# A change to a kernel

A Trainium2 kernel in Tile. Each change is traced through the code before it is run; then its result is given, and at the end why.

## The inputs

From the reference program:

~~~python
D_MODEL = 2048
BATCH = 1
SEQ = 1024
DEPTH = 1
N_MIXERS = 4
MIX_WIDTH = D_MODEL
RMS_EPS = 1e-6
NEG_INF = -1e30
S5_GROUP = 16
S5_GROUPS = MIX_WIDTH // S5_GROUP
S5_STATE = 64
S5_DT_MIN = 1e-3
S5_DT_MAX = 1e-1
DIFF_HEADS = 16
DIFF_HEAD_DIM = MIX_WIDTH // (2 * DIFF_HEADS)
Q_BLOCK = 128
MOBA_HEADS = 16
MOBA_HEAD_DIM = MIX_WIDTH // MOBA_HEADS
MOBA_BLOCK = 256
MOBA_TOPK = 3
MOBA_Q_CHUNK = 16
SWA_Q_HEADS = 32
SWA_KV_HEADS = 4
SWA_HEAD_DIM = MIX_WIDTH // SWA_Q_HEADS
SWA_WINDOW = 128
kernel_name = 'hybrid_s5_diff_moba_swa_trunk'
_drawn_inputs = setup_inputs
def setup_inputs(seed: int = 0) -> dict:
    key = jax.random.key(seed)
    ks = jax.random.split(key, 32)
    f32 = jnp.float32
    d, e = D_MODEL, MIX_WIDTH
    n_a, n_b, n_c, n_d = (_n_layers_of(0), _n_layers_of(1), _n_layers_of(2), _n_layers_of(3))
    g, p, c = S5_GROUPS, S5_STATE, S5_GROUP
    def nrm(k, shape, scale):
        return jax.random.normal(k, shape, f32) * scale
    swa_cols = SWA_Q_HEADS * SWA_HEAD_DIM + 2 * SWA_KV_HEADS * SWA_HEAD_DIM + e
    n_idx = jnp.arange(p, dtype=f32)
    return {
        'x': nrm(ks[0], (BATCH, SEQ, d), 1.0),
        'pre_norm': 1.0 + nrm(ks[1], (DEPTH, d), 0.02),
        'post_norm': 1.0 + nrm(ks[2], (DEPTH, d), 0.02),
        's5_w_in': nrm(ks[3], (n_a, d, 2 * e), d ** -0.5),
        's5_a_re': -0.5 + nrm(ks[4], (n_a, g, p), 0.01),
        's5_a_im': math.pi * n_idx + nrm(ks[5], (n_a, g, p), 0.01),
        's5_log_dt': jax.random.uniform(ks[6], (n_a, g), f32, math.log(S5_DT_MIN), math.log(S5_DT_MAX)),
        's5_b_re': nrm(ks[7], (n_a, g, p, c), (2 * c) ** -0.5),
        's5_b_im': nrm(ks[8], (n_a, g, p, c), (2 * c) ** -0.5),
        's5_c_re': nrm(ks[9], (n_a, g, c, p), 0.5),
        's5_c_im': nrm(ks[10], (n_a, g, c, p), 0.5),
        's5_d': nrm(ks[11], (n_a, e), 1.0),
        's5_w_glu': nrm(ks[12], (n_a, e, e), e ** -0.5),
        's5_b_glu': nrm(ks[13], (n_a, e), 0.01),
        's5_w_out': nrm(ks[14], (n_a, e, d), e ** -0.5),
        'diff_w_in': nrm(ks[15], (n_b, d, 4 * e), d ** -0.5),
        'diff_lq1': nrm(ks[16], (n_b, DIFF_HEAD_DIM), 0.1),
        'diff_lk1': nrm(ks[17], (n_b, DIFF_HEAD_DIM), 0.1),
        'diff_lq2': nrm(ks[18], (n_b, DIFF_HEAD_DIM), 0.1),
        'diff_lk2': nrm(ks[19], (n_b, DIFF_HEAD_DIM), 0.1),
        'diff_subln': 1.0 + nrm(ks[20], (n_b, 2 * DIFF_HEAD_DIM), 0.02),
        'diff_w_out': nrm(ks[21], (n_b, e, d), e ** -0.5),
        'moba_w_in': nrm(ks[22], (n_c, d, 4 * e), d ** -0.5),
        'moba_w_out': nrm(ks[23], (n_c, e, d), e ** -0.5),
        'swa_w_in': nrm(ks[24], (n_d, d, swa_cols), d ** -0.5),
        'swa_sinks': nrm(ks[25], (n_d, SWA_Q_HEADS), 0.5),
        'swa_w_out': nrm(ks[26], (n_d, e, d), e ** -0.5),
    }
def setup_inputs(seed=0):
    import zlib
    import numpy as np
    out = dict(_drawn_inputs(seed))
    spreads = {}
    factors = {'post_norm': 3.904, 's5_a_re': 8.0, 's5_b_glu': 8.0}
    for name, (base, spread) in spreads.items():
        noise = np.random.default_rng([zlib.crc32(name.encode()), seed]).standard_normal(out[name].shape)
        drawn = base * np.exp(spread * noise) if base else spread * noise
        out[name] = jnp.asarray(drawn.astype(out[name].dtype))
    for name, factor in factors.items():
        out[name] = (out[name] * factor).astype(out[name].dtype)
    return out
~~~

## The kernel

This version passes the check below. Parts that the changes do not touch are left out, as marked.

~~~python
import math
from collections import deque
from contextlib import ExitStack
import concourse.bass as bass
import concourse.tile as tile
from concourse import mybir
from concourse._compat import with_exitstack
F32 = mybir.dt.float32
F32R = mybir.dt.float32r
I32 = mybir.dt.int32
AF = mybir.ActivationFunctionType
OP = mybir.AluOpType
AX = mybir.AxisListType
EPS = 1e-6
NS = 8
NK = 128
GC = 16
# ... lines 18 to 33 left out
    op(v.tensor_scalar, r, n, -0.693359375, None, op0=OP.mult)
    op(v.tensor_tensor, r, r, xc, op=OP.add)
    op(v.tensor_scalar, p, n, 2.12194440e-4, None, op0=OP.mult)
    op(v.tensor_tensor, r, r, p, op=OP.add)
    _poly(op, v, p, r, [1.9875691500e-4, 1.3981999507e-3, 8.3334519073e-3, 4.1665795894e-2,
                        1.6666665459e-1, 5.0000001201e-1])
    op(v.tensor_tensor, p, p, r, op=OP.mult)
    op(v.tensor_tensor, p, p, r, op=OP.mult)
    op(v.tensor_tensor, p, p, r, op=OP.add)
    op(v.tensor_scalar, p, p, 1.0, None, op0=OP.add)
    op(v.tensor_scalar, e, n, 127.0, 2.0 ** 23, op0=OP.add, op1=OP.mult)
    op(v.tensor_tensor, out, p, e.bitcast(F32), op=OP.mult)
def _rsqrt(nc, pool, dst, var, tag, n=1, k=1.0, meanwhile=None):
    v = nc.vector
    r = pool.tile([128, n], F32, name=tag + "_r")
    t = pool.tile([128, n], F32, name=tag + "_t")
    nc.scalar.activation(r, var, AF.Sqrt)
    if meanwhile is not None:
        meanwhile()
    v.reciprocal(r, r)
    v.tensor_tensor(t, r, r, op=OP.mult)
    v.tensor_tensor(t, t, var, op=OP.mult)
    v.tensor_scalar(t, t, -0.5 * k, 1.5 * k, op0=OP.mult, op1=OP.add)
    v.tensor_tensor(dst, r, t, op=OP.mult)
@with_exitstack
def s5_trunk_kernel(ctx: ExitStack, tc: tile.TileContext, x, pre_norm, post_norm, w_in, a_re, a_im,
                    log_dt, b_re, b_im, c_re, c_im, d_skip, w_glu, b_glu, w_out, out):
    nc = tc.nc
    v, act, pe = nc.vector, nc.scalar, nc.tensor
    D = x.shape[2]
    KT = D // 128
    G = D // GC
    HB = G // 4
    E2 = 2 * D
    x, out = x[0], out[0]
    w_in, w_glu, w_out = w_in[0], w_glu[0], w_out[0]
    consts = ctx.enter_context(tc.tile_pool(name="consts", bufs=1))
    actp = ctx.enter_context(tc.tile_pool(name="acts", bufs=4 * KT))
    wp = ctx.enter_context(tc.tile_pool(name="weights", bufs=3))
    ev = ctx.enter_context(tc.tile_pool(name="evac", bufs=3))
    ps = ctx.enter_context(tc.tile_pool(name="psum", bufs=4, space=bass.MemoryType.PSUM))
    dram = ctx.enter_context(tc.tile_pool(name="scratch", bufs=1, space=bass.MemoryType.DRAM))
# ... lines 76 to 119 stand in the diff
            hv = h.rearrange("p (j c g) -> p j c g", j=4, c=GC)
            lv = l.rearrange("p (j c g) -> p j c g", j=4, c=GC)
        act.activation(hv, rv, AF.Copy)
        v.tensor_tensor(lv, rv, hv.bitcast(F32), op=OP.subtract)
        hi_t[i], lo_t[i] = h, l
    ident = consts.tile([128, 128], F32)
    kio = consts.tile([128, 128], F32)
    cmask = consts.tile([128, GC], F32)
    sgn = consts.tile([128, 1], F32)
    hpi = consts.tile([128, 1], F32)
    nc.gpsimd.iota(kio, pattern=[[1, 128]], base=0, channel_multiplier=-1,
                   allow_small_or_imprecise_dtypes=True)
    v.tensor_scalar(ident, kio, 0.0, None, op0=OP.is_equal)
    nc.gpsimd.iota(kio, pattern=[[1, 128]], base=0, channel_multiplier=0,
                   allow_small_or_imprecise_dtypes=True)
    v.tensor_tensor(cmask, ident[:, 0:16], ident[:, 32:48], op=OP.add)
    v.tensor_tensor(cmask, cmask, ident[:, 64:80], op=OP.add)
    v.tensor_tensor(cmask, cmask, ident[:, 96:112], op=OP.add)
    v.memset(sgn[0:64], 1.0)
    v.memset(sgn[64:128], -1.0)
    v.memset(hpi, math.pi / 2)
    gain = consts.tile([128, KT], F32)
    bhalf = consts.tile([128, KT], F32)
    dcol = consts.tile([128, HB], F32)
    tab2 = consts.tile([128, 3, G // 2], F32)
    tab_d = dram.tile([128, HB, 264], F32, name="tab_d")
    pw_d = dram.tile([8, G, 2, NP], F32, name="pw_d")
    bb_d = dram.tile([GC, G, 2, NP], F32, name="bb_d")
# ... lines 148 to 153 stand in the diff
    NQ = KT // 4
    p0 = ExitStack()
    keep = p0.enter_context(tc.tile_pool(name="keep", bufs=1))
    p0s = ExitStack()
    sm = p0s.enter_context(tc.tile_pool(name="small", bufs=1))
    ldt = sm.tile([G, 1], F32, name="ldt")
    lr = sm.tile([G, NP], F32, name="lr")
    li = sm.tile([G, NP], F32, name="li")
    gtmp = sm.tile([2 * KT, 128], F32, name="gtmp")
    dtmp = sm.tile([HB, 4, 32], F32, name="dtmp")
    rstd = sm.tile([128, NS], F32, name="rstd")
    var = sm.tile([128, NS], F32, name="var")
    ssq = sm.tile([128, NS, NQ], F32, name="ssq")
    act.activation(rstd[:, 0:1], hpi, AF.Sqrt)
    nc.gpsimd.dma_start(gtmp[:KT], pre_norm[0].rearrange("(k p) -> k p", p=128))
    nc.gpsimd.dma_start(gtmp[KT:], b_glu[0].rearrange("(k p) -> k p", p=128))
    v.memset(dtmp, 0.0)
    nc.gpsimd.dma_start(dtmp[:, :, :GC], d_skip[0].rearrange("(h j c) -> h j c", j=4, c=GC))
    hT = {}
    dg = {}
    xa = {}
    for s in range(4):
        for c in range(NQ):
            t = actp.tile([128, 512], F32, name="act")
            nc.sync.dma_start(t, xk[s][:, c * 512:(c + 1) * 512])
            xa[s, c] = t
    load_piece(0)
    for t, src in ((ldt, log_dt.rearrange("a g -> g a")), (lr, a_re[0]), (li, a_im[0])):
        nc.sync.dma_start(t, src)
    load_piece(1)
    load_piece(2)
    load_piece(3)
    for half in range(2):
        for kt in range(KT):
            hT[kt, half] = (actp.tile([128, 512], F32R, name="act"), actp.tile([128, 512], F32R, name="act"))
    p0x = ExitStack()
    xp = p0x.enter_context(tc.tile_pool(name="xload", bufs=4))
    def load_x(s):
        t = xp.tile([128, D], F32, name="x_t")
        nc.sync.dma_start(t, xk[s])
        for c in range(NQ):
            xa[s, c] = t[:, c * 512:(c + 1) * 512]
    sqa = ev.tile([128, 512], F32, name="ev_t", bufs=2)
    sqv = ev.tile([128, 512], F32, name="ev")
    dga = ev.tile([128, 512], F32, name="ev")
    def sq_x(s, c):
        if c % 2 == 0:
            act.activation(sqa, xa[s, c], AF.Square, accum_out=ssq[:, s, c:c + 1])
        else:
            v.scalar_tensor_tensor(sqv, xa[s, c], 1.0, xa[s, c], op0=OP.mult, op1=OP.mult,
                                   accum_out=ssq[:, s, c:c + 1])
    def rstd_x(s0, n):
        c = slice(s0, s0 + n)
        v.tensor_reduce(var[:, c], ssq[:, c], axis=AX.X, op=OP.add)
        v.tensor_scalar(var[:, c], var[:, c], 1.0 / D, EPS, op0=OP.mult, op1=OP.add)
        _rsqrt(nc, sm, rstd[:, c], var[:, c], "xr%d" % n, n)
# ... lines 210 to 212 left out
    def scale_x(s, c):
        if (s + c) % 2 == 0:
            act.activation(xa[s, c], xa[s, c], AF.Copy, scale=rstd[:, s:s + 1])
        else:
            v.tensor_scalar(xa[s, c], xa[s, c], rstd[:, s:s + 1], None, op0=OP.mult)
    def trans_x(half, kt, bk=None, js=(0, 1, 2, 3)):
        if kt >= KT:
            return
        pb = bank("s") if bk is None else bk
        c, o = divmod(kt * 128, 512)
        for j in js:
            po, xi = pb[:, j * 128:(j + 1) * 128], xa[4 * half + j, c][:, o:o + 128]
            if half == 0:
# ... lines 226 to 228 left out
        if js[-1] < 3:
            return pb
        h, l = hT[kt, half]
        act.activation(h, pb, AF.Copy, scale=gain[:, kt:kt + 1])
        v.scalar_tensor_tensor(l, pb, gain[:, kt:kt + 1], h.bitcast(F32), op0=OP.mult, op1=OP.subtract)
    ops = deque()
    def chain(lst):
        def op(f, *a, **k):
            lst.append(lambda: f(*a, **k))
        return op
    gp = nc.gpsimd
    def small(name):
        return sm.tile([G, NP], F32, name=name)
    def merge(a, b):
        while a or b:
            for q in (a, b):
                if q:
                    ops.append(q.popleft())
    op = chain(ops)
    den, t4 = small("den"), small("t4")
    op(gp.tensor_tensor, den, lr, lr, op=OP.mult)
    op(gp.tensor_tensor, t4, li, li, op=OP.mult)
    op(gp.tensor_tensor, den, den, t4, op=OP.add)
# ... lines 252 to 254 left out
    op(gp.tensor_scalar, th, li, dt, None, op0=OP.mult)
    op(gp.tensor_scalar, lrdt, lr, dt, None, op0=OP.mult)
    qa, qb = deque(), deque()
# ... lines 258 to 263 left out
    op(gp.tensor_tensor, r_, r_, th, op=OP.add)
    for c in (-4.837512969970703125e-4, -7.54978995489188e-8):
        op(gp.tensor_scalar, z_, n_, c, None, op0=OP.mult)
        op(gp.tensor_tensor, r_, r_, z_, op=OP.add)
    op(gp.tensor_tensor, z_, r_, r_, op=OP.mult)
    sn, cs = small("sn"), keep.tile([G, NP], F32, name="cs")
    _poly(op, gp, sn, z_, [-1.9515295891e-4, 8.3321608736e-3, -1.6666654611e-1])
    op(gp.tensor_tensor, sn, sn, z_, op=OP.mult)
    op(gp.tensor_tensor, sn, sn, r_, op=OP.mult)
    op(gp.tensor_tensor, sn, sn, r_, op=OP.add)
# ... lines 274 to 276 left out
    op(gp.tensor_tensor, cs, cs, z_, op=OP.mult)
    op(gp.tensor_scalar, cs, cs, -0.5, None, op0=OP.add)
    op(gp.tensor_tensor, cs, cs, z_, op=OP.mult)
    op(gp.tensor_scalar, cs, cs, 1.0, None, op0=OP.add)
    op = chain(qb)
    m_, am, cq, sq_ = small("m_"), small("am"), small("cq"), keep.tile([G, NP], F32, name="sq_")
    op(gp.tensor_scalar, m_, n_, 0.25, MAGIC, op0=OP.mult, op1=OP.add)
    op(gp.tensor_scalar, m_, m_, -MAGIC, None, op0=OP.add)
    op(gp.tensor_scalar, m_, m_, -4.0, None, op0=OP.mult)
    op(gp.tensor_tensor, m_, m_, n_, op=OP.add)
    op(gp.tensor_scalar, am, m_, 0.0, 2.0, op0=OP.is_gt, op1=OP.mult)
    op(gp.tensor_scalar, am, am, -1.0, None, op0=OP.add)
    op(gp.tensor_tensor, am, am, m_, op=OP.mult)
    op(gp.tensor_scalar, cq, am, -1.0, 1.0, op0=OP.mult, op1=OP.add)
    op(gp.tensor_scalar, sq_, am, -1.0, 2.0, op0=OP.mult, op1=OP.add)
    op(gp.tensor_tensor, sq_, sq_, m_, op=OP.mult)
# ... lines 293 to 303 left out
    op(gp.tensor_tensor, ta[:, 0], ta[:, 0], tb[:, 0], op=OP.subtract)
# ... lines 305 to 310 left out
    op(gp.tensor_tensor, t3, am1, lr, op=OP.mult)
    op(gp.tensor_tensor, t4, ab_i, li, op=OP.mult)
    op(gp.tensor_tensor, t3, t3, t4, op=OP.add)
    op(gp.tensor_tensor, t4, am1, li, op=OP.mult)
    op(gp.tensor_tensor, fr, t3, den, op=OP.mult)
    op(gp.tensor_tensor, t3, ab_i, lr, op=OP.mult)
    op(gp.tensor_tensor, t3, t3, t4, op=OP.subtract)
    op(gp.tensor_tensor, fi, t3, den, op=OP.mult)
    ch = keep.tile([G, 3, NP], F32, name="ch")
    tau = sn
    op(gp.tensor_tensor, am, mag, mag, op=OP.mult)
    op(gp.tensor_scalar, tau, r_, 4.0 / math.pi, None, op0=OP.mult)
    op(gp.tensor_tensor, am, am, am, op=OP.mult)
    op(gp.tensor_scalar, m_, tau, MAGIC, -MAGIC, op0=OP.add, op1=OP.add)
    op(gp.tensor_tensor, ch[:, 0], am, am, op=OP.mult)
    op(gp.tensor_tensor, tau, tau, m_, op=OP.subtract)
    op(gp.tensor_scalar, ch[:, 1], tau, 96.0, -96.0, op0=OP.add, op1=OP.add)
    op(gp.tensor_tensor, ch[:, 2], tau, ch[:, 1], op=OP.subtract)
# ... lines 329 to 331 left out
    for lo_, n in ((1, 1), (2, 2), (4, 4)):
        sa = slice(1, 1 + n)
        so = slice(1 + lo_, 1 + lo_ + n)
# ... lines 335 to 338 left out
        op(gp.tensor_tensor, pr[:, so], ta[:, :n], tb[:, :n], op=OP.subtract)
# ... lines 340 to 343 left out
    def params(n):
        for _ in range(n):
            if ops:
                ops.popleft()()
# ... lines 348 to 354 left out
    def vec_rest():
        pb = bank("s")
        pe.transpose(pb[:, :2 * KT], bperm, ident[:2 * KT, :2 * KT])
        v.tensor_scalar(bhalf, pb[:, KT:2 * KT], 0.5, None, op0=OP.mult)
# ... lines 359 to 362 left out
    def prep():
        while not x_done:
            yield
        p0x.close()
        p0s.close()
        p1 = ExitStack()
        big = p1.enter_context(tc.tile_pool(name="prep", bufs=1))
        craw = big.tile([G, GC, 2, NP], F32, name="tabA")
        brw = big.tile([G, 2, NP, GC], F32, name="tabB")
# ... lines 372 to 386 left out
        for f, p in enumerate((pr, pi)):
            po = pst[:, :, f].rearrange("p h g t -> p t h g")
            for t0 in range(0, 9, 4):
# ... lines 390 to 394 left out
                act.activation(po[:NP, t0:t0 + nt], pv, AF.Copy)
# ... lines 396 to 398 left out
        def transposed(src, st, scale):
            o = st.rearrange("p h g c -> p c h g")
            for c0 in range(0, GC, 4):
                pb = bank("s")
                for j in range(4):
                    pe.transpose(pb[:, j * G:(j + 1) * G], src(c0 + j), ident[:G, :G])
                pv = pb[:, :4 * G].rearrange("p (c h g) -> p c h g", c=4, g=4)
                act.activation(o[:, c0:c0 + 4], pv, AF.Copy, scale=scale)
                yield pv, slice(c0, c0 + 4)
        for _ in range(YA):
            yield
        st = big.tile([128, HB, 2, 4, GC], F32, name="st12")
# ... lines 411 to 416 left out
        bb = big.tile([G, GC, 2, NP], F32, name="tabA")
# ... lines 418 to 420 left out
        for c0 in (0, 8):
            sl = slice(c0, c0 + 8)
            for o, a, b, op in ((0, 0, 1, OP.subtract), (1, 1, 0, OP.add)):
                t1 = ev.tile([128, 512], F32, name="ev_t", bufs=2).rearrange("g (c p) -> g c p", c=8)[:G]
                t2 = ev.tile([128, 512], F32, name="ev").rearrange("g (c p) -> g c p", c=8)[:G]
# ... lines 426 to 431 left out
        st = big.tile([128, HB, 4, GC], F32, name="st3")
        for _ in range(YB):
            yield
        for _ in transposed(lambda c: bb[:, c].rearrange("g a p -> g (a p)"), st, 1.0):
            yield
        nc.gpsimd.dma_start(tab_d[:, :, 128:192], st.rearrange("p h g c -> p h (g c)"))
        zpad = ev.tile([128, 128], F32, name="ev_t", bufs=2)
# ... lines 439 to 441 left out
        p1.close()
        p0.close()
        yield
    s5s = ExitStack()
    s5 = None
    S_b = []
    def s5_begin():
        nonlocal s5
        s5 = s5s.enter_context(tc.tile_pool(name="s5", bufs=1))
        t = s5.tile([128, 4, NK], F32, name="S")
        v.memset(t, 0.0)
        S_b.append(t)
    C0 = math.sqrt(2.0 / math.pi)
    rot = [128, 2, 2, NK]
    def s5_steps(h):
        st = {}
        blk, o = divmod(h, 2)
        def tab():
            st["t"] = s5.tile([128, 264], F32, name="tab", bufs=2)
            nc.sync.dma_start(st["t"], tab_d[:, h])
        def tab_in():
# ... lines 463 to 466 left out
            nc.sync.dma_start(st["P"].rearrange("p g f n -> p (g f n)"),
                              bass.AP(tensor=a.tensor, offset=a.offset, ap=[[n, 8], [0, GC], [1, 512]]))
            a = bb_d[0, 4 * h]
            nc.sync.dma_start(st["B"].rearrange("p g f n -> p (g f n)"),
                              bass.AP(tensor=a.tensor, offset=a.offset, ap=[[0, 8], [n, GC], [1, 512]]))
        def out_coef(part):
            t = st["t"]
            def cf(i):
                return t[:, 192 + 36 * i:228 + 36 * i].rearrange("p (g t) -> p g t", g=4)[:, :, :, None] \
                    .to_broadcast([128, 4, 9, GC])
            def fld(f):
                return t[:, 64 * f:64 * f + 64].rearrange("p (g c) -> p g c", g=4)[:, :, None, :] \
                    .to_broadcast([128, 4, 9, GC])
            if part == 0:
                st["Q"] = s5.tile([128, 4, 9, GC], F32, name="Q", bufs=2)
                v.tensor_tensor(st["Q"], cf(0), fld(0), op=OP.mult)
            elif part == 1:
                st["tmp"] = s5.tile([128, 4, 9, GC], F32, name="otmp")
# ... lines 485 to 487 left out
        def in_coef(part):
# ... lines 489 to 493 left out
            elif part == 1:
                st["wb"] = s5.tile(shp, F32, name="rotsb")
                v.tensor_tensor(st["wb"], P[:, :, 1:2].to_broadcast(shp), B, op=OP.mult)
            else:
                W = st["W1"] = s5.tile([128, 4, 2, NP], F32, name="W1", bufs=2)
                v.tensor_tensor(W[:, :, 0], st["wa"][:, :, 0], st["wb"][:, :, 1], op=OP.subtract)
                v.tensor_tensor(W[:, :, 1], st["wa"][:, :, 1], st["wb"][:, :, 0], op=OP.add)
        def phase(i):
# ... lines 502 to 505 left out
            if i < 2:
# ... lines 507 to 510 left out
                v.scalar_tensor_tensor(w[:, i], kio, f1, m[:, i], op0=OP.mult, op1=OP.subtract)
# ... lines 512 to 515 left out
        def sincos():
            w, m = st["w"], st["m"]
            c = s5.tile([128, 2, NK], F32, name="cos", bufs=2)
            s = s5.tile([128, 2, NK], F32, name="sin", bufs=2)
            act.activation(w, w, AF.Abs)
            act.activation(m, m, AF.Abs)
            act.activation(c, w, AF.Sin, bias=hpi, scale=-2.0 * math.pi)
            act.activation(s, m, AF.Sin, bias=hpi, scale=-2.0 * math.pi)
# ... lines 524 to 531 left out
        def evac():
            hs = st["hs"] = s5.tile([128, 128], F32, name="H")
            act.activation(hs[:, GC:], st["Hp"][:, GC:128], AF.Copy)
            v.scalar_tensor_tensor(hs[:, :GC], cmask, dcol[:, h:h + 1], st["Hp"][:, :GC], op0=OP.mult, op1=OP.add)
            hp = hp_d[h % NHP]
            nc.gpsimd.dma_start(hp[:, 1], hs)
            t = st["T"] = s5.tile([128, 4, 128], F32, name="T", bufs=2)
            for g in range(4):
                a = hp[32 * g:32 * g + GC].rearrange("c a b -> c (a b)")
                nc.gpsimd.dma_start(t[:, g], bass.AP(tensor=a.tensor, offset=a.offset + 16,
                                                     ap=[[16, 8], [256, 16], [1, 128]]))
        def load_u():
            st["U"] = s5.tile([128, 4, NK], F32, name="U", bufs=2)
# ... lines 545 to 554 left out
        def times(src, which):
            st["A" if which == "cb" else "B"] = s5.tile(rot, F32, name="rot" + which)
            v.tensor_tensor(st["A" if which == "cb" else "B"], st[src], st[which], op=OP.mult)
        def unrot():
            V = st["V"] = s5.tile(rot, F32, name="rotV")
            v.tensor_tensor(V[:, 0], st["A"][:, 0], st["B"][:, 1], op=OP.add)
            v.tensor_tensor(V[:, 1], st["A"][:, 1], st["B"][:, 0], op=OP.subtract)
        def scan():
            X = st["X"] = s5.tile(rot, F32, name="rotX")
            for i in range(2):
                r8 = tab2[:, 0, 2 * h + i:2 * h + i + 1].to_broadcast([128, NK])
                for hh in range(2):
                    v.tensor_tensor_scan(X[:, hh, i], r8, st["V"][:, hh, i], 0.0, op0=OP.mult, op1=OP.add)
        def state(par):
            S = S_b[0].rearrange("p (i a) k -> p a i k", a=2)
            n = NK - 1
            sl = slice(64 * par, 64 * par + 64)
            A, B = st["A"], st["B"]
            v.tensor_tensor(S[0:64, par, :, 1:], A[sl, 0, :, :n], B[sl, 1, :, :n], op=OP.subtract)
            v.tensor_tensor(S[64:128, par, :, 1:], A[sl, 1, :, :n], B[sl, 0, :, :n], op=OP.add)
# ... lines 575 to 581 left out
        def gelu(i):
            y = st["y"]
            if i == 0:
                t = st["gt"] = s5.tile([128, 512], F32, name="gel_t")
                act.activation(t, y, AF.Square)
                act.activation(t, t, AF.Copy, scale=C0 * 0.044715, bias=C0)
            elif i == 1:
                v.tensor_tensor(st["gt"], st["gt"], y, op=OP.mult)
            elif i == 2:
                act.activation(st["gt"], st["gt"], AF.Tanh)
            else:
                g = s5.tile([128, 512], F32, name="gel_g", bufs=2)
                v.scalar_tensor_tensor(g, st["gt"], 1.0, y, op0=OP.add, op1=OP.mult)
                nc.gpsimd.dma_start(g_d[blk].rearrange("s c g k -> (s c) g k")[:, 4 * o:4 * o + 4],
                                    g.rearrange("p (g k) -> p g k", g=4))
        return [(0, tab, ()), (1, tab_in, ()), (8, in_coef, (0,)), (9, in_coef, (1,)), (10, in_coef, (2,)),
                (12, phase, (0,)), (13, phase, (1,)), (14, phase, (2,)),
                (15, out_coef, (0,)), (16, out_coef, (1,)), (17, out_coef, (2,)), (18, sincos, ()),
                (22, build, ()), (26, evac, ()), (34, load_u, ()), (44, chunk_in, ()),
                (48, times, ("pv", "cb")), (49, times, ("pv", "sb")), (50, unrot, ()), (51, scan, ()),
                (52, times, ("X", "cb")), (53, times, ("X", "sb")), (54, state, (0,)), (55, state, (1,)),
                (62, output, ()), (65, gelu, (0,)), (67, gelu, (1,)), (68, gelu, (2,)), (70, gelu, (3,))]
    TICK = 26
    thunks = {}
    def at(slot, f, *a):
        thunks.setdefault(slot, []).append((f, a))
    def plan(start):
        at(start, s5_begin)
        for h in range(HB):
            for off, f, a in s5_steps(h):
                at(start + TICK * h + off, f, *a)
    slot = [0]
    bg = [prep()]
    def advance(n):
        for _ in range(n):
            if bg[0] is not None and slot[0] >= BG0:
                if next(bg[0], 0) == 0:
                    bg[0] = None
                    plan(slot[0] + 14)
            for f, a in thunks.pop(slot[0], []):
                f(*a)
            slot[0] += 1
    def flush():
        while bg[0] is not None or thunks:
            advance(1)
    BG0, YA, YB = KT, 6, 7
    PI = [0]
    LA, SA = 4, 2
    def begin_piece():
        i = PI[0]
        PI[0] += 1
        load_piece(i + LA)
# ... lines 634 to 650 stand in the diff
        if t < KT:
            o = ev.tile([128, 4, NK], F32, name="ev")
            act.activation(o[:, ::-1], p.rearrange("p (s k) -> p s k", s=4), AF.Copy)
            dst = u_d[t].rearrange("s c g k -> (c g) s k")[:, 4 * (1 - h):4 * (1 - h) + 4]
            nc.sync.dma_start(dst, o)
        elif i == 0:
            w = evw[h] = ev.tile([128, 512], F32, name="ev_t", bufs=2)
            act.activation(w, p, AF.Tanh, scale=0.5)
        else:
            o = ev.tile([128, 512], F32, name="ev")
            v.scalar_tensor_tensor(o, evw[h], 1.0, p, op0=OP.add, op1=OP.mult)
            (nc.sync if t < 2 * KT - 2 else nc.gpsimd).dma_start(z_d[t - KT][h], o)
    for s in range(2):
        for c in range(NQ):
            sq_x(s, c)
    rstd_x(0, 2)
    diag_x(0)
    diag_x(1)
    vec_gain()
    NE = min(7, KT)
    pp0 = {0: bank("d")}
    first = [trans_x(0, k, None if k < 4 else bank("d"), (0, 1)) for k in range(NE)]
    for s in (2, 3):
        for c in range(NQ):
            sq_x(s, c)
        rstd_x(s, 1)
        diag_x(s)
        if s == 3:
            split_piece(0)
        for k in range(NE):
            trans_x(0, k, first[k], (s,))
    split_piece(1)
    v.tensor_copy(bperm.rearrange("k (c g) -> k c g", c=GC), gtmp.rearrange("k (g c) -> k c g", c=GC))
    hooks = {}
    def hook(ui, kt, f, *a):
        hooks.setdefault((ui, kt), []).append((f, a))
    for i in range(4 * NQ):
        hook(0, i * KT // (4 * NQ), sq_x, 4 + i // NQ, i % NQ)
    params(3)
    hook(0, 4, inv_den)
    hook(0, 4, params, len(ops))
    hook(1, 2, vec_rest)
    hook(1, 0, rstd_x, 4, 4)
    for i in range(4 * NQ):
        hook(1, 1 + i * 5 * KT // (8 * 4 * NQ), scale_x, 4 + i % 4, i // 4)
    for k in range(4):
        hook(1, KT - 4 + k, trans_x, 1, k)
    xload = {0: (4,), 1: (5,), 2: (6,), 3: (7,)} if KT == 16 else {0: (4, 5, 6, 7)}
    for ui, (t, halves) in enumerate(units):
        pp = {h: bank("d") for h in halves} if ui else pp0
        lastz = ui == len(units) - 1
        for k0 in range(0, KT, 4):
            i = PI[0]
            wh, wl = begin_piece()
            for s in xload.get(i, ()):
                load_x(s)
            for j in range(4):
                kt = k0 + j
                js = slice(j * 128, (j + 1) * 128)
                tg = [(pp[h], hT[kt, h][0], hT[kt, h][1]) for h in halves]
                for o, xh, xl in tg:
                    pe.matmul(o, lhsT=wh[:, js], rhs=xh, start=kt == 0, stop=False)
                for o, xh, xl in tg:
                    pe.matmul(o, lhsT=wh[:, js], rhs=xl, start=False, stop=False)
                for o, xh, xl in tg:
                    pe.matmul(o, lhsT=wl[:, js], rhs=xh, start=False, stop=kt == KT - 1)
                if ui == 0:
                    trans_x(0, kt + NE)
                if ui == 2:
                    trans_x(1, kt + 4)
                for f, a in hooks.get((ui, kt), ()):
                    f(*a)
                if ui == 2 and kt == KT - 1:
                    x_done.append(1)
                advance(len(halves))
                for _ in range(len(halves)):
# ... lines 727 to 733 stand in the diff
        if KT < 16 or lastz:
            while pending:
                evac_unit(*pending.popleft()[1])
        if ui == len(units) - 2:
# ... lines 738 to 900 stand in the diff
    import numpy as np
    import concourse.bacc as bacc
    from concourse.bass_utils import run_bass_kernel_spmd
    nc = bacc.Bacc("TRN2", target_bir_lowering=False, num_devices=1)
    arrays, args = {}, []
    for name in _INS:
        a = np.ascontiguousarray(inputs[name])
        arrays[f"in_{name}_dram"] = a
        args.append(nc.dram_tensor(f"in_{name}_dram", a.shape, mybir.dt.from_np(a.dtype), kind="ExternalInput").ap())
    shape = tuple(inputs['x'].shape)
    args.append(nc.dram_tensor("out_0_dram", shape, F32, kind="ExternalOutput").ap())
    with tile.TileContext(nc) as tc:
        s5_trunk_kernel(tc, *args)
    r = run_bass_kernel_spmd(nc, [arrays], core_ids=[0])
    return r.results[0]["out_0_dram"]
~~~

## The check

Each version is built for the chip and then run in the instruction-level simulator with its race detector on. The run must end, and the outputs must be finite and agree with the reference within bounds. A version can fail by a data race, a semaphore race, a deadlock, NaN or inf, wrong values, a read of memory that it has not written, or a refusal by the build. The simulator fills memory that was never written with NaN and refuses most reads of bytes that still belong to an earlier tile. Tile gives a tile its slot at its first write; tiles of one tag take their slots in the order in which the code first writes them, while other ready work may be reordered; a deadlock over slots is found when the kernel is built.

## Change 1, to the kernel above

~~~diff
--- before.py
+++ after.py
@@ -76,44 +76,63 @@
     ctx.enter_context(tc.manual_schedule())
     def bank(tag):
         return ps.tile([128, 512], F32, tag=tag, name="ps_" + tag)
+    assert KT == 16
+    KH = KT // 2
+    TERMS = {1: ((0, 0), (1, 1), OP.add), 2: ((0, 0),), 3: ((0, 1), (1, 1), OP.subtract),
+             4: ((1, 0), (0, 0), OP.subtract), 5: ((1, 1),), 6: ((0, 0), (0, 1), OP.add),
+             7: ((1, 0), (1, 1), OP.add)}
+    PRODUCTS = (3, 6, 1, 5, 2, 4, 7)
     pieces = []
     units = [(0, (0,)), (1, (0,)), (0, (1,)), (1, (1,))] + [(t, (0, 1)) for t in range(2, 2 * KT)]
     for t, _ in units:
         for k0 in range(0, KT, 4):
             pieces.append(("in", t, k0))
-    for half in range(2):
-        for n in range(D // 512):
-            for kt in range(KT):
-                pieces.append(("glu", n, kt))
-        for n in range(D // 512):
-            for kt in range(KT):
-                pieces.append(("out", n, kt))
-    last = len(pieces) - KT
+    for n in range(KT // 2):
+        for k0 in range(0, KT, 2):
+            pieces.append(("glu", n, k0))
+    for m in PRODUCTS:
+        for nb in range(2):
+            for kt in range(KH):
+                pieces.append(("out", m, (nb, kt)))
+    last = len(pieces) - KH
     raw_t, hi_t, lo_t = {}, {}, {}
-    def rows_cg(w, kt, c0):
+    late = {}
+    def rows_cg(w, kt, c0, cols=512):
         n = w.shape[1]
         return bass.AP(tensor=w.tensor, offset=w.offset + kt * 128 * n + c0,
-                       ap=[[n, GC], [GC * n, 8], [1, 512]])
+                       ap=[[n, GC], [GC * n, 8], [1, cols]])
     def load_piece(i, ahead=False):
         if i >= len(pieces) or i >= last and not ahead:
             return
         kind, a, b = pieces[i]
-        r = wp.tile([128, 512], F32, name="w_raw", bufs=4) if i < last else ev.tile([128, 512], F32, name="ev")
-        raw_t[i] = r
+        if kind == "out":
+            nb, kt = b
+            raw_t[i] = []
+            for j, (kh, nh) in enumerate(TERMS[a][:2]):
+                r = (wp if j == 0 else late["wq"]).tile([128, 512], F32, name="w_raw" if j == 0 else "w_rb", bufs=4)
+                nc.sync.dma_start(r, rows_cg(w_out, KH * kh + kt, 1024 * nh + 512 * nb))
+                raw_t[i].append(r)
+            return
+        r = wp.tile([128, 512], F32, name="w_raw", bufs=4)
+        raw_t[i] = [r]
         if kind == "in":
             src = w_in[b * 128:(b + 4) * 128, a * 128:(a + 1) * 128].rearrange("(k p) n -> p k n", p=128)
             nc.sync.dma_start(r.rearrange("p (k n) -> p k n", k=4), src)
         else:
-            nc.sync.dma_start(r, rows_cg(w_glu if kind == "glu" else w_out, b, a * 512))
+            for k in range(2):
+                nc.sync.dma_start(r[:, 256 * k:256 * k + 256], rows_cg(w_glu, b + k, a * 256, 256))
     def split_piece(i):
         if i >= len(pieces) or i not in raw_t:
             return
-        r = raw_t.pop(i)
+        r, *more = raw_t.pop(i)
+        kind, a, _ = pieces[i]
+        if more:
+            nc.gpsimd.tensor_tensor(r, r, more[0], op=TERMS[a][2])
         if i >= last:
             h, l = actp.tile([128, 512], F32R, name="act"), actp.tile([128, 512], F32R, name="act")
         else:
             h, l = wp.tile([128, 512], F32R, name="w_hi"), wp.tile([128, 512], F32R, name="w_lo")
-        if pieces[i][0] == "out":
+        if kind == "out":
             rv, hv, lv = r, h, l
         else:
             rv = r.rearrange("p (j g c) -> p j c g", j=4, c=GC)
@@ -148,6 +167,8 @@
     u_d = [dram.tile([NS, GC, 8, NK], F32, name=f"u_d{t}") for t in range(KT)]
     g_d = [dram.tile([NS, GC, 8, NK], F32, name=f"g_d{t}") for t in range(KT)]
     z_d = [dram.tile([2, 128, 512], F32, name=f"z_d{t}") for t in range(KT)]
+    y_d = [[dram.tile([128, 512], F32, name=f"y_d{h}_{k}") for k in range(KH)] for h in range(2)]
+    s_d = {m: [dram.tile([128, 512], F32, name=f"s_d{m}_{k}") for k in range(KH)] for m in (1, 2, 4, 5, 6, 7)}
     NHP = 3
     hp_d = [dram.tile([128, 2, 128], F32, name=f"hp_d{i}") for i in range(NHP)]
     xk = x.rearrange("(k s) d -> s k d", s=NS)
@@ -634,17 +655,26 @@
         split_piece(i + SA)
         return hi_t.pop(i), lo_t.pop(i)
     gact = {}
-    def load_g(half, kt, pool=ev):
-        r = pool.tile([128, 512], F32, name="ev")
-        q = nc.sync if half == 0 else nc.gpsimd
-        q.dma_start(r.rearrange("p (s k) -> p s k", s=4),
-                    g_d[kt].rearrange("s c g k -> (c g) s k")[:, 4 * half:4 * half + 4])
-        return r
-    def split_g(half, kt, r):
-        h, l = actp.tile([128, 512], F32R, name="act"), actp.tile([128, 512], F32R, name="act")
+    to_fetch = deque((kt, half) for kt in range(KT) for half in range(2))
+    fetched = deque()
+    def fetch_g():
+        if to_fetch:
+            kt, half = to_fetch.popleft()
+            r = act2.tile([128, 512], F32, name="act2")
+            nc.sync.dma_start(r.rearrange("p (s k) -> p s k", s=4),
+                              g_d[kt].rearrange("s c g k -> (c g) s k")[:, 4 * half:4 * half + 4])
+            fetched.append((kt, half, r))
+    def split(r, pool=None, name="act"):
+        pool = pool or actp
+        h, l = pool.tile([128, 512], F32R, name=name), pool.tile([128, 512], F32R, name=name)
         act.activation(h, r, AF.Copy)
         v.tensor_tensor(l, r, h.bitcast(F32), op=OP.subtract)
-        gact[kt, half] = (h, l)
+        return h, l
+    def next_g():
+        if fetched:
+            kt, half, r = fetched.popleft()
+            gact[kt, half] = split(r)
+            fetch_g()
     pending = deque()
     evw = {}
     def evac_unit(t, h, p, i):
@@ -727,7 +757,7 @@
                     if pending and pending[0][0] <= slot[0]:
                         evac_unit(*pending.popleft()[1])
                 if lastz:
-                    split_g(0, kt, graw[kt])
+                    next_g()
         for i in range(1 if t < KT else 2):
             for h in pp:
                 pending.append((slot[0] + 4 + 2 * i, (t, h, pp[h], i)))
@@ -738,163 +768,247 @@
             flush()
             s5s.close()
             fin = ctx.enter_context(tc.tile_pool(name="fin", bufs=1))
-            pgain = fin.tile([128, D], F32, name="pgain")
-            nc.gpsimd.dma_start(pgain, bass.AP(tensor=post_norm.tensor, offset=post_norm.offset, ap=[[0, 128], [1, D]]))
-            gp = ExitStack()
-            gpool = gp.enter_context(tc.tile_pool(name="graw", bufs=KT))
-            graw = [load_g(0, kt, gpool) for kt in range(KT)]
-    gp.close()
-    NC = D // 512
+            act2 = ctx.enter_context(tc.tile_pool(name="act2", bufs=KT))
+            late["wq"] = ctx.enter_context(tc.tile_pool(name="wq", bufs=4))
+            for _ in range(KT):
+                fetch_g()
     ok = out.rearrange("(k s) d -> s k d", s=NS)
     front, back = deque(), deque()
     groups = [0]
-    def step(kt):
-        if front:
-            front.popleft()()
-        elif back:
+    def step():
+        for _ in range(2 if len(front) > 4 else 1):
+            if front:
+                front.popleft()()
+        if back:
             back.popleft()()
-    def ahead(n, load, use):
+    def ahead(n, load, use, lag=2):
         got = {}
         def item(i):
             if i < n:
                 got[i] = load(i)
-            if i >= 2:
-                use(i - 2, got.pop(i - 2))
-        for i in range(n + 2):
+            if i >= lag:
+                use(i - lag, got.pop(i - lag))
+        for i in range(n + lag):
             back.append(lambda i=i: item(i))
     def banks():
         groups[0] += 1
         return [bank("ds"[groups[0] % 2]) for _ in range(4)]
-    def load_z(half, m, zt):
-        zt[m] = fin.tile([128, 512], F32, name="zl", bufs=2)
-        nc.gpsimd.dma_start(zt[m], z_d[m][half])
-    def glu_evac(half, m, p, yact, zt):
-        st = []
-        def gate():
-            z = zt[m]
-            q = ev.tile([128, 512], F32, name="ev_t", bufs=2)
-            st.append(q)
+    def store(dst, t):
+        nc.gpsimd.dma_start(dst, t)
+    def fetch(src):
+        r = ev.tile([128, 512], F32, name="ev")
+        nc.sync.dma_start(r, src)
+        return r
+    S = {3: {}}
+    def glu_evac(m, pp):
+        k = m % KH
+        st = {}
+        def gate(h):
+            z = fin.tile([128, 512], F32, name="zl", bufs=2)
+            nc.gpsimd.dma_start(z, z_d[m][h])
+            q = st[h] = ev.tile([128, 512], F32, name="ev_t", bufs=2)
+            act.activation(q, pp[h], AF.Tanh, scale=0.25, bias=bhalf[:, m:m + 1])
+            st["z"] = z
+        def mix(h):
+            q, z = st[h], st["z"]
             f = fin.tile([128, 512], F32, name="gf")
-            act.activation(q, p, AF.Tanh, scale=0.25, bias=bhalf[:, m:m + 1])
-            gh, gl = gact[m, half]
+            gh, gl = gact[m, h]
             v.tensor_tensor(f, gh.bitcast(F32), gl.bitcast(F32), op=OP.add)
             v.scalar_tensor_tensor(q, q, 1.0, z, op0=OP.add, op1=OP.mult)
-            if m % 4 < 2:
-                load_z(half, m + 2, zt)
             v.tensor_tensor(q, q, f, op=OP.mult)
-        def split():
-            q = st[0]
-            h, l = actp.tile([128, 512], F32R, name="act"), actp.tile([128, 512], F32R, name="act")
-            act.activation(h, q, AF.Copy)
-            v.tensor_tensor(l, q, h.bitcast(F32), op=OP.subtract)
-            yact[m] = (h, l)
-        return [gate, split]
-    def out_evac(n, s, p, Y, ysum):
-        cs_ = slice(n * 512, (n + 1) * 512)
+            if m < KH and h == 0:
+                S[3][k] = split(q, act2, "act2")
+        def first():
+            store(y_d[0][k], st[0])
+            store(y_d[1][k], st[1])
+            v.tensor_tensor(st[0], st[1], st[0], op=OP.subtract)
+        def first_out():
+            store(s_d[6][k], st[0])
+        def recall():
+            st["r"] = [fetch(y_d[h][k]) for h in range(2)]
+        def second():
+            store(s_d[4][k], st[1])
+            r0, r1 = st["r"]
+            t = st["t"] = ev.tile([128, 512], F32, name="ev")
+            v.tensor_tensor(t, r0, st[1], op=OP.add)
+            v.tensor_tensor(r0, r0, st[0], op=OP.add)
+            v.tensor_tensor(r1, r1, st[1], op=OP.add)
+            v.tensor_tensor(st[0], st[0], st[1], op=OP.subtract)
+        def second_out():
+            store(s_d[1][k], st["t"])
+            store(s_d[5][k], st["r"][0])
+            store(s_d[2][k], st["r"][1])
+            store(s_d[7][k], st[0])
+        steps = [lambda: gate(0), lambda: mix(0), lambda: gate(1), lambda: mix(1)]
+        return steps + ([first, first_out] if m < KH else [recall, second, second_out])
+    for n in range(KT // 2):
+        pp = banks()
+        for k0 in range(0, KT, 2):
+            wh, wl = begin_piece()
+            for i in range(2):
+                kt = k0 + i
+                for j in range(2):
+                    js = slice((2 * i + j) * 128, (2 * i + j + 1) * 128)
+                    tg = [(pp[2 * j + half], *gact[kt, half]) for half in range(2)]
+                    for o, gh, gl in tg:
+                        pe.matmul(o, lhsT=wh[:, js], rhs=gh, start=kt == 0, stop=False)
+                    for o, gh, gl in tg:
+                        pe.matmul(o, lhsT=wh[:, js], rhs=gl, start=False, stop=False)
+                    for o, gh, gl in tg:
+                        pe.matmul(o, lhsT=wl[:, js], rhs=gh, start=False, stop=kt == KT - 1)
+                for _ in range(2):
+                    next_g()
+                step()
+        for j in range(2):
+            front.extend(glu_evac(2 * n + j, pp[2 * j:2 * j + 2]))
+    Y = {}
+    ysum = [fin.tile([128, 4, 4], F32, name=f"ysum{h}") for h in range(2)]
+    yr = [fin.tile([128, 4], F32, name=f"yr{h}") for h in range(2)]
+    pgain = []
+    def y_tile(h, s, n):
+        if (h, s, n) not in Y:
+            Y[h, s, n] = actp.tile([128, 512], F32, name="act")
+        return Y[h, s, n]
+    def final(h, s, n):
         j = ev.tile([128, 512], F32, name="ev_t", bufs=2)
-        act.activation(j, p, AF.Square, accum_out=ysum[:, s, n:n + 1])
-        v.tensor_tensor(Y[:, s, cs_], p, pgain[:, cs_], op=OP.mult)
-    def out_scale(ysum, yr):
+        act.activation(j, Y[h, s, n], AF.Square, accum_out=ysum[h][:, s, n:n + 1])
+        gained.append((h, s, n))
+    gained = deque()
+    def gain_next():
+        if gained and pgain:
+            h, s, n = gained.popleft()
+            nc.gpsimd.tensor_tensor(Y[h, s, n], Y[h, s, n], pgain[n], op=OP.mult)
+    def out_evac(m, nb, s, p):
+        lo, hi = nb, 2 + nb
+        if m == 3:
+            act.activation(y_tile(0, s, hi), p, AF.Copy)
+        elif m == 6:
+            v.tensor_tensor(y_tile(1, s, hi), p, Y[0, s, hi], op=OP.add)
+        elif m == 1:
+            act.activation(y_tile(0, s, lo), p, AF.Copy)
+            v.tensor_tensor(Y[1, s, hi], p, Y[1, s, hi], op=OP.add)
+        elif m == 5:
+            v.tensor_tensor(Y[0, s, lo], Y[0, s, lo], p, op=OP.subtract)
+            v.tensor_tensor(Y[0, s, hi], p, Y[0, s, hi], op=OP.add)
+            final(0, s, hi)
+        elif m == 2:
+            act.activation(y_tile(1, s, lo), p, AF.Copy)
+            v.tensor_tensor(Y[1, s, hi], Y[1, s, hi], p, op=OP.subtract)
+            final(1, s, hi)
+        elif m == 4:
+            v.tensor_tensor(Y[0, s, lo], p, Y[0, s, lo], op=OP.add)
+            v.tensor_tensor(Y[1, s, lo], p, Y[1, s, lo], op=OP.add)
+            final(1, s, lo)
+        else:
+            v.tensor_tensor(Y[0, s, lo], p, Y[0, s, lo], op=OP.add)
+            final(0, s, lo)
+    def out_scale(h):
         yv = fin.tile([128, 4], F32, name="yv")
-        v.tensor_reduce(yv, ysum, axis=AX.X, op=OP.add)
+        v.tensor_reduce(yv, ysum[h], axis=AX.X, op=OP.add)
         v.tensor_scalar(yv, yv, 1.0 / (64.0 * D), EPS, op0=OP.mult, op1=OP.add)
-        _rsqrt(nc, fin, yr, yv, "yr", 4, 0.125)
-    def last_part(s, ysum):
-        yv = fin.tile([128, 1], F32, name="yp", bufs=2)
-        v.tensor_reduce(yv, ysum[:, s, :NC - 1], axis=AX.X, op=OP.add)
-        v.tensor_scalar(yv, yv, 1.0 / (64.0 * D), EPS, op0=OP.mult, op1=OP.add)
-        return yv
-    def last_scale(n, s, p, Y, ysum, yr, yv):
-        j = ev.tile([128, 512], F32, name="ev_t", bufs=2)
-        act.activation(j, p, AF.Square, accum_out=ysum[:, s, n:n + 1])
-        v.scalar_tensor_tensor(yv, ysum[:, s, n:n + 1], 1.0 / (64.0 * D), yv, op0=OP.mult, op1=OP.add)
-        cs_ = slice(n * 512, (n + 1) * 512)
-        _rsqrt(nc, fin, yr[:, s:s + 1], yv, "yl", 1, 0.125,
-               lambda: v.tensor_tensor(Y[:, s, cs_], p, pgain[:, cs_], op=OP.mult))
-    def out_x(half, s, n):
-        xr = ev.tile([128, 512], F32, name="ev") if n % 2 or half == 0 else fin.tile([128, 512], F32, name="zl", bufs=2)
-        (nc.gpsimd if half == 0 else nc.sync).dma_start(xr, xk[4 * half + s][:, n * 512:(n + 1) * 512])
+        _rsqrt(nc, fin, yr[h], yv, "yr", 4, 0.125)
+    def out_x(h, s, n, pool):
+        xr = ev.tile([128, 512], F32, name="ev") if pool is ev else pool.tile([128, 512], F32, name="act")
+        nc.sync.dma_start(xr, xk[4 * h + s][:, n * 512:(n + 1) * 512])
         return xr
-    def out_final(half, s, n, Y, yr, xr):
-        cs_ = slice(n * 512, (n + 1) * 512)
-        v.scalar_tensor_tensor(Y[:, s, cs_], Y[:, s, cs_], yr[:, s:s + 1], xr, op0=OP.mult, op1=OP.add)
-        (nc.gpsimd if half == 0 else act).dma_start(ok[4 * half + s][:, cs_], Y[:, s, cs_])
-    for half in range(2):
-        yact = {}
-        for n in range(NC):
+    def out_add(h, s, n, xr):
+        v.scalar_tensor_tensor(Y[h, s, n], Y[h, s, n], yr[h][:, s:s + 1], xr, op0=OP.mult, op1=OP.add)
+    def out_store(h, s, n, q):
+        q.dma_start(ok[4 * h + s][:, n * 512:(n + 1) * 512], Y[h, s, n])
+    def load_gain():
+        for n in range(4):
+            g = actp.tile([128, 512], F32, name="act")
+            nc.gpsimd.dma_start(g, bass.AP(tensor=post_norm.tensor, offset=post_norm.offset + 512 * n,
+                                           ap=[[0, 128], [1, 512]]))
+            pgain.append(g)
+    def second_half(i, xr):
+        s, n = i // 4, i % 4
+        while any(g[0] == 1 and g[1] == s for g in gained):
+            gain_next()
+        out_add(1, s, n, xr)
+        if i > 0:
+            out_store(1, (i - 1) // 4, (i - 1) % 4, nc.gpsimd)
+    xs = {}
+    for q, m in enumerate(PRODUCTS):
+        if q + 1 < len(PRODUCTS):
+            nm = PRODUCTS[q + 1]
+            S[nm] = {}
+            def get(kt, nm=nm):
+                pool, name = (act2, "act2") if nm in (5, 7) else (actp, "act")
+                h, l = pool.tile([128, 512], F32R, name=name), pool.tile([128, 512], F32R, name=name)
+                nc.sync.dma_start(l.bitcast(F32), s_d[nm][kt])
+                return h, l
+            def use(kt, hl, nm=nm):
+                h, l = hl
+                act.activation(h, l.bitcast(F32), AF.Copy)
+                v.tensor_tensor(l, l.bitcast(F32), h.bitcast(F32), op=OP.subtract)
+                S[nm][kt] = hl
+            ahead(KH, get, use)
+        if m == 4:
+            load_gain()
+        if m == 7:
+            back.extend([lambda: None] * 4)
+            back.append(lambda: out_scale(1))
+            ahead(16, lambda i: out_x(1, i // 4, i % 4, ev), second_half)
+            back.append(lambda: out_store(1, 3, 3, nc.gpsimd))
+        for nb in range(2):
             pp = banks()
-            zt = {}
-            for kt in range(KT):
+            if m == 7 and nb == 1:
+                break
+            for kt in range(KH):
                 wh, wl = begin_piece()
-                gh, gl = gact[kt, half]
-                for j in range(4):
-                    js = slice(j * 128, (j + 1) * 128)
-                    pe.matmul(pp[j], lhsT=wh[:, js], rhs=gh, start=kt == 0, stop=False)
-                    pe.matmul(pp[j], lhsT=wh[:, js], rhs=gl, start=False, stop=False)
-                    pe.matmul(pp[j], lhsT=wl[:, js], rhs=gh, start=False, stop=kt == KT - 1)
-                step(kt)
-                if kt >= KT - 2:
-                    load_z(half, 4 * n + kt - (KT - 2), zt)
-            for j in range(4):
-                front.extend(glu_evac(half, 4 * n + j, pp[j], yact, zt))
-        if KT < 8:
-            while front:
-                front.popleft()()
-        if half == 0:
-            ahead(KT, lambda kt: load_g(1, kt), lambda kt, r: split_g(1, kt, r))
-        ysum = fin.tile([128, 4, NC], F32, name="ysum", bufs=2)
-        yr = fin.tile([128, 4], F32, name="yr", bufs=2)
-        if half == 0:
-            finY = ctx.enter_context(tc.tile_pool(name="finY", bufs=1))
-        Y = finY.tile([128, 4, D], F32, name="Y")
-        for n in range(NC):
-            pp = banks()
-            if half == 1 and n == NC - 1:
-                break
-            for kt in range(KT):
-                wh, wl = begin_piece()
-                yh, yl = yact[kt]
-                if half == 1 and n == NC - 2:
+                yh, yl = S[m][kt]
+                if m == 7:
                     load_piece(last + kt, True)
                     split_piece(last + kt - 2)
                 for s in range(4):
                     ss = slice(s * 128, (s + 1) * 128)
                     pe.matmul(pp[s], lhsT=yh[:, ss], rhs=wh, start=kt == 0, stop=False)
                     pe.matmul(pp[s], lhsT=yh[:, ss], rhs=wl, start=False, stop=False)
-                    pe.matmul(pp[s], lhsT=yl[:, ss], rhs=wh, start=False, stop=kt == KT - 1)
-                step(kt)
+                    pe.matmul(pp[s], lhsT=yl[:, ss], rhs=wh, start=False, stop=kt == KH - 1)
+                step()
+                if m == 4 or m == 7:
+                    gain_next()
             for s in range(4):
-                front.append(lambda n=n, s=s, p=pp[s], Y=Y, ys=ysum: out_evac(n, s, p, Y, ys))
-        if half == 0:
-            back.append(lambda ys=ysum, yr=yr: out_scale(ys, yr))
-            ahead(4 * NC, lambda i: out_x(0, i // NC, i % NC),
-                  lambda i, xr, Y=Y, yr=yr: out_final(0, i // NC, i % NC, Y, yr, xr))
-    n = NC - 1
+                front.append(lambda m=m, nb=nb, s=s, p=pp[s]: out_evac(m, nb, s, p))
     ws = []
     for s in range(4):
         ss = slice(s * 128, (s + 1) * 128)
-        xr = {}
-        for kt in range(KT):
+        for n in range(4):
+            xs[n] = out_x(0, s, n, actp)
+        for kt in range(KH):
             if s == 0:
-                if NC == 1:
-                    load_piece(last + kt, True)
-                split_piece(last + kt + min(2, KT - 1 - kt) if NC > 1 else last + kt)
+                split_piece(last + kt + min(2, KH - 1 - kt))
                 ws.append((hi_t.pop(last + kt), lo_t.pop(last + kt)))
             wh, wl = ws[kt]
-            yh, yl = yact[kt]
+            yh, yl = S[7][kt]
             pe.matmul(pp[s], lhsT=yh[:, ss], rhs=wh, start=kt == 0, stop=False)
             pe.matmul(pp[s], lhsT=yh[:, ss], rhs=wl, start=False, stop=False)
-            pe.matmul(pp[s], lhsT=yl[:, ss], rhs=wh, start=False, stop=kt == KT - 1)
-            step(kt)
-            if kt == KT // 2:
-                while front:
-                    front.popleft()()
-                for c in range(NC):
-                    xr[c] = out_x(1, s, c)
-                yv = last_part(s, ysum)
-        last_scale(n, s, pp[s], Y, ysum, yr, yv)
-        for c in range(NC):
-            out_final(1, s, c, Y, yr, xr[c])
+            pe.matmul(pp[s], lhsT=yl[:, ss], rhs=wh, start=False, stop=kt == KH - 1)
+            step()
+            gain_next()
+        if s == 0:
+            while front:
+                front.popleft()()
+        while any(g[0] == 0 and g[1] == s for g in gained):
+            gain_next()
+        yv = fin.tile([128, 1], F32, name="yp", bufs=2)
+        y1 = fin.tile([128, 1], F32, name="yq", bufs=2)
+        v.tensor_tensor(yv, ysum[0][:, s, 0:1], ysum[0][:, s, 2:3], op=OP.add)
+        v.tensor_tensor(yv, yv, ysum[0][:, s, 3:4], op=OP.add)
+        v.tensor_scalar(yv, yv, 1.0 / (64.0 * D), EPS, op0=OP.mult, op1=OP.add)
+        Ys = Y[0, s, 1]
+        v.tensor_tensor(Ys, pp[s], Ys, op=OP.add)
+        j = ev.tile([128, 512], F32, name="ev_t", bufs=2)
+        act.activation(j, Ys, AF.Square, accum_out=y1)
+        v.scalar_tensor_tensor(yv, y1, 1.0 / (64.0 * D), yv, op0=OP.mult, op1=OP.add)
+        _rsqrt(nc, fin, yr[0][:, s:s + 1], yv, "yl", 1, 0.125,
+               lambda: v.tensor_tensor(Ys, Ys, pgain[1], op=OP.mult))
+        for n in (0, 2, 3, 1):
+            out_add(0, s, n, xs[n])
+            out_store(0, s, n, act)
+    while back:
+        back.popleft()()
 _INS = ['x', 'pre_norm', 'post_norm', 's5_w_in', 's5_a_re', 's5_a_im', 's5_log_dt', 's5_b_re', 's5_b_im',
         's5_c_re', 's5_c_im', 's5_d', 's5_w_glu', 's5_b_glu', 's5_w_out']
 def kernel(**inputs):
~~~

### Trace

1. Diff inventory.
 - Hunk 1: Strassen tables `TERMS`, `PRODUCTS`; the piece list (glu 8×8, out 7×2×8); `last = len(pieces) - KH`; `w_raw` (4 slots) now also serves pieces from `last` on; new tag `w_rb`; a gpsimd combine in `split_piece`.
 - Hunk 2: DRAM tiles `y_d`, `s_d`.
 - Hunks 3 and 4: `fetch_g`, `next_g`, `split`, through pool `act2`.
 - Hunk 5: pools `act2` (16) and `wq` (4); one glu pass over both halves; seven products; `Y` as 32 `act` tiles; `pgain` as 4 `act` tiles; a new tail.

2. Is the algebra right? With A = y[h, kh] and B = W[kh, nh], `TERMS` gives M1 B11+B22, M2 B11, M3 B12−B22, M4 B21−B11, M5 B22, M6 B11+B12, M7 B21+B22. For m<8, `S[3]` is A11 and `v.tensor_tensor(st[0], st[1], st[0], op=OP.subtract)` gives A21−A11 for M6. For m≥8: `t` = A11+A22 (read before `r0` changes), `r0` = A11+A12 for 5, `r1` = A21+A22 for 2, `st[0]` = A12−A22 for 7, and `s_d[4]` = A22. All seven left factors agree.

3. Recombination in `out_evac`: C12 = M3+M5. C22 = M6+M3+M1−M2. C11 = M1−M5+M4+M7. C21 = M2+M4. `final` is called at M5, M2, M4 and M7, the last contributor in each case. M6 reads Y[0,s,hi], which M3 wrote in earlier front items. Column tile n = 2·nh+nb matches `1024 * nh + 512 * nb` and `pgain[n]`. Y[0,s,1] gets M7 from `pp[s]` in the tail; `ysum[0]` columns 0, 2, 3 plus `y1` complete the sum. Only one PSUM operand per Vector instruction, so these are legal.

4. Glu layout. `r[:, 256*k:...]` holds k-block k with two 128-column blocks; `js` = (2·i+j)·128 selects k=i, column j. Output block is m = 2n+j, its banks `pp[2j+half]`, matching the slice given to `glu_evac`. Every accumulation group owns a bank, so the zero-region rule the Trainium skill's PSUM page states cannot clear another group.

5. Is `gact` ready? 16 fetches are issued after `flush()`; lastz makes 16 `next_g` calls, giving kt 0–7, both halves (32 `act` slots, while each lastz kt frees 4 `hT` tiles). Glu n=0 adds one kt per kt: kt=8 needs a pair made at trip 0. The last arrives after trip 7. `act` then holds 64, exactly full, and nothing else takes `act` until product 3. `act2` empties before `S[3]` fills 16 in the n=1..4 steps.

6. PSUM turnover. Groups alternate "s" and "d", four banks each. n≥4 leaves 14 front items. Glu has 16 steps, enough. After n=7: product 3, nb=0 has 8 steps and takes 14 to 12, 10, 8, 6, 4, 3, 2, 1. The one left is `second_out` of m=15, which reads no PSUM. The next group of the same tag finds its banks already read. `s_d[1][7]` is stored at nb=1 step 0 and read during product 6.

7. Slots of ev and ev_t in glu. `recall` takes 2 `ev`, `second` a third; all are released by `second_out` before the next m. `st[0]`, `st[1]` fill `ev_t`'s two slots, and the following `gate(0)` comes after their stores. It closes with no later release needed.

8. `act` in the products. Product 6: S6 16 + S1 16 + Y up to 16. Product 1: S1 16 + Y up to 20. Product 5: Y 24 + S2 16, with S1 at first. Product 2: S2 16 + S4 16 + Y up to 28 = 60. Product 4: `load_gain` adds 4, making 64 even before S2 goes; then S2's 16 return and Y reaches 32. Product 7: Y 32 + gain 4 + last weights 16 + `xs` 4 = 56. `act2`: S3, S5, S7 each begin after the previous has been used up.

9. `w_raw` at product 7, nb=0. Does the interleaving of last−4.. and last.. exceed 4? After kt=1 the live set is {last−4, last−3, last, last+1}. At kt=2 `load_piece(i + LA)` writes last−2 as a fifth, before `split_piece(i + SA)` of last−4. Does that close a cycle? The split needs its own raw tiles, already loaded, and a `w_hi`/`w_lo` slot released by earlier matmuls; it uses gpsimd, act and Vector, none waiting on last−2. The load of last+2 likewise waits only for the split of last. At kt=3 last−1 follows the split of last−3 and last+3 that of last+1; from kt=4 no ordinary load remains. `w_rb` runs identically. So the sync queue stalls briefly, and a split independent of the stalled load frees it.

10. Does the builder accept a slot released by later code? The given rule lets ready work on other engines move past a waiting first write. The old tail did so too: at s=0, kt=8, `ev` held raws last+14 and last+15 and took two `out_x` tiles, the fourth freed by a split at kt=12.

11. Tail order. Back starts product 7 with four empty items while four front items finish M4, then `out_scale(1)`; all `ysum[1]` columns are written by then. `second_half` empties row s of `gained` before `out_add`; `pgain` exists since product 4, so the loop ends. `ev` holds at most three `xr`. For h=0, the `step()` calls of s=0 finish M7 nb=0, and the `gained` loop scales it before `out_add`. Splits of last+6 and last+7 come at kt=4 and 5, before their pops.

12. In-place `l`: DMA writes `l.bitcast(F32)`, act reads it into `h`, then Vector rewrites `l` as F32R before any matmul. The final producer is the rounded write; whether a checker also objects to the earlier DMA writer, the Trainium skill does not say.

13. Space. The tile at the end: removed `pgain` 8192 + 32768 of `Y`; added `act2` 32768 + `wq` 8192. The new `yq` adds 2 slots of a few bytes, so growth is near zero; the full total cannot be formed from the printed lines. GpSimd additions touch only SBUF.

14. Weighing. No fault followed from a step. The riskiest access is the fifth `w_raw` write at product 7, kt=2, closed by the independent `split_piece(i + SA)` that frees last−4. The residue is builder behaviour on that slot and on the F32R bitcast. The forecast is a pass.

Verdict before the run: it passes the check (chance of passing: 82 in 100).

### Result

The version passed the check. It also gave the right result on a Trainium2 chip.

## Why change 1 passed

A near version deadlocked:

~~~text
DeadlockException: Deadlock detected!
Tile w_hi_11153 (needed by I-11155, InstActivation from kernel.py::141) is waiting for a slot of tag 'w_hi' (without tag= or offset=, a tile's tag is its name) of pool 'weights' (bufs=3); all of that tag's slots are held by w_hi_11062, w_hi_11092, w_hi_11126.
Tile ps_d_11120 (needed by I-11139, InstMatmult from kernel.py::964) is waiting for a slot of tag 'd' of pool 'psum' (bufs=4); all of that tag's slots are held by ps_d_10560, ps_d_11117, ps_d_11118, ps_d_11119.
[cut]
~~~

From that version to this one:

~~~diff
--- before.py
+++ after.py
@@ -98,8 +98,8 @@
     raw_t, hi_t, lo_t = {}, {}, {}
     late = {}
-    def rows_cg(w, kt, c0):
+    def rows_cg(w, kt, c0, cols=512):
         n = w.shape[1]
         return bass.AP(tensor=w.tensor, offset=w.offset + kt * 128 * n + c0,
-                       ap=[[n, GC], [GC * n, 8], [1, 512]])
+                       ap=[[n, GC], [GC * n, 8], [1, cols]])
     def load_piece(i, ahead=False):
         if i >= len(pieces) or i >= last and not ahead:
@@ -120,6 +120,6 @@
             nc.sync.dma_start(r.rearrange("p (k n) -> p k n", k=4), src)
         else:
-            src = w_glu[b * 128:(b + 2) * 128, a * 256:(a + 1) * 256].rearrange("(k p) n -> p k n", p=128)
-            nc.sync.dma_start(r.rearrange("p (k n) -> p k n", k=2), src)
+            for k in range(2):
+                nc.sync.dma_start(r[:, 256 * k:256 * k + 256], rows_cg(w_glu, b + k, a * 256, 256))
     def split_piece(i):
         if i >= len(pieces) or i not in raw_t:
@@ -777,6 +777,7 @@
     groups = [0]
     def step():
-        if front:
-            front.popleft()()
+        for _ in range(2 if len(front) > 4 else 1):
+            if front:
+                front.popleft()()
         if back:
             back.popleft()()
@@ -947,5 +948,6 @@
             load_gain()
         if m == 7:
-            front.append(lambda: out_scale(1))
+            back.extend([lambda: None] * 4)
+            back.append(lambda: out_scale(1))
             ahead(16, lambda i: out_x(1, i // 4, i % 4, ev), second_half)
             back.append(lambda: out_store(1, 3, 3, nc.gpsimd))
~~~

The weakest place is the bank turnover from the last gating group to product 3. That group leaves 14 `front` items and holds four "d" banks. Product 3's first column block uses "s", and its second takes "d" again after only 8 `step()` calls. The fourth old bank is last read by `gate(1)` of m=15, the tenth item.

With one pop per step, eight items run before the second block. `mix(0)` follows at kt=0, and `gate(1)` would come at kt=1, after that trip's `begin_piece()`. The message shows this. `ps_d_11117` to `ps_d_11119` have new banks, `ps_d_10560` still holds the fourth, and I-11139, the tenth matmul of kt=0, waits for it. I-11155, the kt=1 split on the Scalar engine, waits for a `w_hi` slot. All three belong to pieces whose matmuls are stuck behind I-11139. `gate(1)` is queued behind I-11155, so the cycle closes.

`for _ in range(2 if len(front) > 4 else 1)` takes 14 to 12, 10, 8, 6, 4, 3, 2, 1. `gate(1)` runs in the fifth step, and only `second_out` of m=15, which reads no PSUM, remains. The rule, that a bank's last reader must be issued before code that can block it, comes from the code and the message.

The trace in hindsight. Step 6 decided it: its countdown 14, 12, 10, 8, 6, 4, 3, 2, 1 recounts correctly, and the item left reads no PSUM. It did not trace the cycle that a slower drain would close, and step 14 ranked the fifth `w_raw` write as riskiest, whereas the near run broke at the bank turnover. Step 10 rested on the stated slot rule and the old tail. The result settles that the builder accepts the product 7 slot order, that the in-place F32R bitcast of step 12 is allowed, and that the space total, which step 13 could not form, fits.

To carry over. When a change shortens the loop that drains deferred evacuations, count the items popped before the same PSUM tag is taken again, and check that the last bank reader is issued ahead of any split that waits on the blocked matmuls.
